# A change to a kernel

A Trainium2 kernel in Tile. Each change is traced through the code before it is run; then its result is given, and at the end why.

## The inputs

From the reference program:

~~~python
D_MODEL = 1024
BATCH = 1
SEQ = 512
DEPTH = 2
GRID_W = 64
D_GROUP = 256
N_GROUPS = 4
D_MIX = N_GROUPS * D_GROUP
HEAD_DIM = 64
CONV_A_WIDTH = 31
CONV_B_WIDTH = 3
SWA_Q_HEADS = D_GROUP // HEAD_DIM
SWA_KV_HEADS = 2
SWA_WINDOW = 128
SWA_BLOCK = 128
NA_HEADS = D_GROUP // HEAD_DIM
NA_KH_MAX = 8
NA_KW = 16
ROPE_THETA = 10000.0
EPS = 1e-6
NEG_INF = -1e30
SPLIT_SIZES = (
    D_GROUP, D_GROUP, D_GROUP,
    D_GROUP, D_GROUP, D_GROUP, D_GROUP,
    SWA_Q_HEADS * HEAD_DIM, SWA_KV_HEADS * HEAD_DIM,
    SWA_KV_HEADS * HEAD_DIM, D_GROUP,
    NA_HEADS * HEAD_DIM, NA_HEADS * HEAD_DIM,
    NA_HEADS * HEAD_DIM, D_GROUP,
)
D_IN = sum(SPLIT_SIZES)
POOL_GROUPS = 4
POOL_GROUP_DIM = D_MODEL // 16
POOL_WIDTH = POOL_GROUPS * POOL_GROUP_DIM
POOL_WINDOWS = (2, 4, 8, 16)
MLA_HEADS = 8
MLA_NOPE_DIM = D_MODEL // 16
MLA_ROPE_DIM = D_MODEL // 32
MLA_V_DIM = D_MODEL // 16
MLA_Q_RANK = 3 * D_MODEL // 8
MLA_KV_RANK = D_MODEL // 4
Q_BLOCK = 128
LRU_HEADS = 4
def setup_inputs(seed=0):
    out = dict(first_inputs(seed))
    for name, value in second_inputs(seed + 1).items():
        if name != "x":
            out[name + "_2"] = value
    return out
def setup_inputs(seed=0):
    import zlib
    import numpy as np
    out = dict(_drawn_inputs(seed))
    spreads = {}
    factors = {'conv_a_b': 4.096,
     'ln_a_g': 3.239,
     'ln_a_b': 8.0,
     'swa_sink': 8.0,
     'na_rpb': 8.0,
     'g_q_2': 8.0,
     'g_kv_2': 6.788,
     'b_lru_a_2': 48.336,
     'b_lru_x_2': 23.309,
     'b_gate_2': 8.0}
    for name, (base, spread) in spreads.items():
        noise = np.random.default_rng([zlib.crc32(name.encode()), seed]).standard_normal(out[name].shape)
        drawn = base * np.exp(spread * noise) if base else spread * noise
        out[name] = __import__('jax').numpy.asarray(drawn.astype(out[name].dtype))
    for name, factor in factors.items():
        out[name] = (out[name] * factor).astype(out[name].dtype)
    return out
~~~

## The kernel

This version passes the check below.

~~~python
from contextlib import ExitStack
import numpy as np
import concourse.bass as bass
import concourse.tile as tile
from concourse import mybir
from concourse._compat import with_exitstack
F32 = mybir.dt.float32
F32R = mybir.dt.float32r
I32 = mybir.dt.int32
AF = mybir.ActivationFunctionType
ALU = mybir.AluOpType
AX = mybir.AxisListType
PSUM = bass.MemoryType.PSUM
P = 128
S = 512
D = 1024
KD = D // P
DEPTH = 2
EPS = 1e-6
NEG = -1e30
FLOOR = -3.0e38
CH = 1024
WORK = 11
PROBS = 2
RAW, WBUF = 2, 2
AU, AV, AZ, BB, BC, BX, BZ, CQ, CK, CV, CZ, DQ, DK, DV, DZ = 0, 2, 4, 6, 8, 10, 12, 14, 16, 17, 18, 20, 22, 24, 26
SWA_ORDER = (0, 2, 1, 3)
_VECS = [
    ("norm_g", DEPTH, D), ("conv_a_b", DEPTH, 256), ("ln_a_g", DEPTH, 256), ("ln_a_b", DEPTH, 256),
    ("final_norm_g", 1, D), ("g_mix_2", DEPTH, D), ("pool_scale_2", DEPTH, 256), ("g_q_2", DEPTH, 384),
    ("g_kv_2", DEPTH, 256), ("conv_b_2", DEPTH, 256), ("b_lru_a_2", DEPTH, 256), ("b_lru_x_2", DEPTH, 256),
    ("lru_lambda_2", DEPTH, 256), ("b_gate_2", DEPTH, 3072), ("g_ffn_2", DEPTH, D), ("g_final_2", 1, D),
]
_CONVS = [("conv_a_w", DEPTH, 31), ("conv_b_w", DEPTH, 3), ("conv_w_2", DEPTH, 4)]
VCOL = {}
_n = 0
for _name, _l, _w in _VECS:
    VCOL[_name] = (_n, _w // P)
    _n += _l * _w // P
for _name, _l, _w in _CONVS:
    VCOL[_name] = (_n, 2 * _w)
    _n += _l * 2 * _w
NVEC = _n
@with_exitstack
def two_blocks(ctx: ExitStack, tc: tile.TileContext, g: dict):
    nc = tc.nc
    V, A, G, T = nc.vector, nc.scalar, nc.gpsimd, nc.tensor
    cst = ctx.enter_context(tc.tile_pool(name="cst", bufs=1))
    wp = ctx.enter_context(tc.tile_pool(name="wp", bufs=1))
    ap_ = ctx.enter_context(tc.tile_pool(name="act", bufs=1))
    ps = ctx.enter_context(tc.tile_pool(name="ps", bufs=1, space=PSUM))
    cnt = [0]
    def uniq(n):
        cnt[0] += 1
        return f"{n}_{cnt[0]}"
    def work(n="w", shape=(P, S), dt=F32):
        return ap_.tile(list(shape), dt, tag="work", name=uniq(n), bufs=WORK)
    def gate(n="g", shape=(P, S), dt=F32):
        return ap_.tile(list(shape), dt, tag="gate", name=uniq(n), bufs=16)
    def hl(n="hl", dt=F32R):
        return ap_.tile([P, S], dt, tag="hl", name=uniq(n), bufs=32)
    def small(n="s", dt=F32):
        return ap_.tile([P, 8], dt, tag="small", name=uniq(n), bufs=24)
    def mmps(n="mm"):
        return ps.tile([P, S], F32, tag="mm", name=uniq(n), bufs=3)
    def auxps(n="aux"):
        return ps.tile([P, S], F32, tag="aux", name=uniq(n), bufs=1)
    def scps(n="sc"):
        return ps.tile([P, S], F32, tag="sc", name=uniq(n), bufs=2)
    def tps(n="t"):
        return ps.tile([P, S], F32, tag="t", name=uniq(n), bufs=1)
    def ops(n="o"):
        return ps.tile([P, S], F32, tag="o", name=uniq(n), bufs=1)
    x = [ap_.tile([P, S], F32, tag=f"x{k}", name=f"x{k}", bufs=1) for k in range(KD)]
    vec = cst.tile([P, NVEC], F32, name="vec")
    nc.sync.dma_start(out=vec, in_=g["vec"])
    nc.sync.dma_start(out=x[0], in_=g["xT"][0:P, :])
    def col(name, l, c):
        o, w = VCOL[name]
        o += l * w + c
        return vec[:, o : o + 1]
    def const(name, shape, queue=nc.sync):
        t = cst.tile(list(shape), F32, name="c_" + name)
        queue.dma_start(out=t, in_=g[name])
        return t
    ones = cst.tile([P, P], F32, name="ones")
    G.memset(ones, 1.0)
    mean256 = cst.tile([P, P], F32, name="mean256")
    G.memset(mean256, 1.0 / 256)
    ident_r = cst.tile([P, P], F32R, name="ident_r")
    def split(src, hi, lo, scale=None, n=None):
        if scale is None:
            A.activation(hi, src, AF.Copy)
            V.tensor_tensor(lo, src, hi.bitcast(F32), op=ALU.subtract)
        else:
            A.activation(hi, src, AF.Copy, scale=scale)
            V.scalar_tensor_tensor(lo, src, scale, hi.bitcast(F32), op0=ALU.mult, op1=ALU.subtract)
    def split_tile(src, scale=None, n="h"):
        hi, lo = hl(n + "h"), hl(n + "l")
        split(src, hi, lo, scale)
        return hi, lo
    def weights(dram, kk, m):
        n = kk * m
        raw = wp.tile([P, CH], F32, tag="raw", name=uniq("raw"), bufs=RAW)
        nc.sync.dma_start(out=raw[:, :n], in_=dram)
        hi = wp.tile([P, CH], F32R, tag="whi", name=uniq("whi"), bufs=WBUF)
        lo = wp.tile([P, CH], F32R, tag="wlo", name=uniq("wlo"), bufs=WBUF)
        split(raw[:, :n], hi[:, :n], lo[:, :n])
        h = hi[:, :n].rearrange("p (k m) -> p k m", k=kk)
        l = lo[:, :n].rearrange("p (k m) -> p k m", k=kk)
        return h, l
    def mm3(out, terms):
        n = len(terms)
        for i, ((wh, wl), (xh, xl)) in enumerate(terms):
            T.matmul(out, lhsT=wh, rhs=xh, start=(i == 0), stop=False)
            T.matmul(out, lhsT=wh, rhs=xl, start=False, stop=False)
            T.matmul(out, lhsT=wl, rhs=xh, start=False, stop=(i == n - 1))
    def gemm(dram, xs, out=None, w=None):
        kk = len(xs)
        h, l = w or weights(dram, kk, P)
        out = mmps() if out is None else out
        mm3(out, [((h[:, k, :], l[:, k, :]), xs[k]) for k in range(kk)])
        return out
    def token_sums(parts):
        p = auxps("ss")
        for i, t in enumerate(parts):
            T.matmul(p, lhsT=ones, rhs=t, start=(i == 0), stop=(i == len(parts) - 1))
        ss, junk = small("ss"), work("pick")
        for b in range(4):
            V.tensor_tensor_reduce(out=junk[:, b * P : (b + 1) * P], in0=p[:, b * P : (b + 1) * P], in1=ident, scale=1.0,
                                   scalar=0.0, op0=ALU.mult, op1=ALU.add, accum_out=ss[:, b : b + 1])
        return ss[:, :4]
    def mean_eps(ss, n):
        v = small("v")[:, :4]
        V.tensor_scalar(v, ss, 1.0 / n, EPS, op0=ALU.mult, op1=ALU.add)
        return v
    def rsqrt(v):
        y, t = small("y")[:, :4], small("t")[:, :4]
        V.tensor_scalar(y.bitcast(I32), v.bitcast(I32), 1, None, op0=ALU.arith_shift_right)
        V.tensor_scalar(y.bitcast(I32), y.bitcast(I32), -1.0, float(0x5F3759DF), op0=ALU.mult, op1=ALU.add)
        for _ in range(3):
            V.tensor_tensor(t, y, y, op=ALU.mult)
            V.scalar_tensor_tensor(t, t, -0.5, v, op0=ALU.mult, op1=ALU.mult)
            V.scalar_tensor_tensor(y, t, 1.5, y, op0=ALU.add, op1=ALU.mult)
        return y
    def spread(y, n="rstd"):
        yh, yl = small("yh", dt=F32R)[:, :4], small("yl", dt=F32R)[:, :4]
        V.tensor_copy(yh, y)
        V.tensor_tensor(yl, y, yh.bitcast(F32), op=ALU.subtract)
        p = auxps("sp")
        for b in range(4):
            o = p[:, b * P : (b + 1) * P]
            T.matmul(o, lhsT=yh[:, b : b + 1].to_broadcast([P, P]), rhs=ident_r, start=True, stop=False)
            T.matmul(o, lhsT=yl[:, b : b + 1].to_broadcast([P, P]), rhs=ident_r, start=False, stop=True)
        r = ap_.tile([P, S], F32, tag="rstd", name=uniq(n), bufs=3)
        A.activation(r, p, AF.Copy)
        return r
    def rstd_of(parts, n):
        return spread(rsqrt(mean_eps(token_sums(parts), n)))
    class SumSq:
        def __init__(self, eng=G):
            self.acc, self.last, self.eng = None, None, eng
        def add(self, src, scale=1.0):
            sq = work("sq")
            A.activation(sq, src, AF.Square, scale=scale)
            if self.last is not None:
                if self.acc is None:
                    self.acc = self.last
                else:
                    new = work("sqa")
                    self.eng.tensor_tensor(new, self.acc, self.last, op=ALU.add)
                    self.acc = new
            self.last = sq
        def parts(self, at_once=False):
            if self.acc is None:
                return [self.last]
            if at_once:
                return [self.acc, self.last]
            new = work("sqa")
            V.tensor_tensor(new, self.acc, self.last, op=ALU.add)
            return [new]
    def transpose_into(out, in_):
        T.matmul(out, lhsT=in_, rhs=ident, is_transpose=True, start=True, stop=True)
    def rope(t, pm, cos, sin, out):
        rot = auxps("rot")
        T.matmul(rot, lhsT=pm, rhs=t, start=True, stop=True)
        a, b = work("ra"), work("rb")
        V.tensor_tensor(a, t, cos, op=ALU.mult)
        V.tensor_tensor(b, rot, sin, op=ALU.mult)
        V.tensor_tensor(out, a, b, op=ALU.add)
    class Probs:
        def __init__(self, keys):
            self.keys = keys
            self.off = [0]
            for b0, b1 in keys:
                self.off.append(self.off[-1] + (b1 - b0) * P)
        def rows(self, i):
            return self.p[:, self.off[i] : self.off[i + 1]]
        def block(self, i, b):
            o = self.off[i] + (b - self.keys[i][0]) * P
            return self.p[:, o : o + P]
        def softmax(self, score, mask_of, scale, sinks=None, norm=A):
            self.p = ap_.tile([P, 10 * P], F32, tag="prob", name=uniq("p"), bufs=PROBS)
            m, sm = small("m")[:, :4], small("sm")[:, :4]
            for i, (b0, b1) in enumerate(self.keys):
                sc = scps()
                n = (b1 - b0) * P
                score(sc[:, :n], i, b0, b1)
                V.tensor_tensor_reduce(out=self.rows(i), in0=sc[:, :n], in1=mask_of(i), scale=1.0, scalar=FLOOR,
                                       op0=ALU.add, op1=ALU.max, accum_out=m[:, i : i + 1])
                if i == 1:
                    yield
            nm = small("nm")[:, :4]
            if sinks is None:
                V.tensor_scalar(nm, m, -scale, None, op0=ALU.mult)
            else:
                V.tensor_scalar(nm, m, -scale, sinks[1], op0=ALU.mult, op1=ALU.min)
            yield
            for i in range(4):
                A.activation(self.rows(i), self.rows(i), AF.Exp, bias=nm[:, i : i + 1], scale=scale,
                             accum_out=sm[:, i : i + 1])
            if sinks is not None:
                es = small("es")[:, :4]
                A.activation(es, nm, AF.Exp, bias=sinks[0])
                V.tensor_tensor(sm, sm, es, op=ALU.add)
            rs = small("rs")[:, :4]
            V.reciprocal(rs, sm)
            for i in range(4):
                if norm is A:
                    A.activation(self.rows(i), self.rows(i), AF.Copy, scale=rs[:, i : i + 1])
                else:
                    V.tensor_scalar(self.rows(i), self.rows(i), rs[:, i : i + 1], None, op0=ALU.mult)
            yield
    def pv_blocks(pr, v, out):
        for i, (b0, b1) in enumerate(pr.keys):
            n = (b1 - b0) * P
            pt = tps()
            for b in range(b0, b1):
                transpose_into(pt[:, (b - b0) * P : (b - b0 + 1) * P], pr.block(i, b))
            pts = ap_.tile([P, S], F32, tag="pth", name=uniq("pt"), bufs=2)
            A.activation(pts[:, :n], pt[:, :n], AF.Copy)
            for b in range(b0, b1):
                T.matmul(out[:, i * P : (i + 1) * P], lhsT=v(b), rhs=pts[:, (b - b0) * P : (b - b0 + 1) * P],
                         start=(b == b0), stop=(b == b1 - 1))
            if i % 2:
                yield
    def pv_band(pr, v, out):
        for b in range(4):
            q0, q1 = max(b - 1, 0), min(b + 2, 4)
            w = (q1 - q0) * P
            pt = tps()
            for i in range(q0, q1):
                transpose_into(pt[:, (i - q0) * P : (i - q0 + 1) * P], pr.block(i, b))
            hi = ap_.tile([P, S], F32R, tag="pth", name=uniq("pth"), bufs=2)
            lo = ap_.tile([P, S], F32R, tag="ptl", name=uniq("ptl"), bufs=2)
            split(pt[:, :w], hi[:, :w], lo[:, :w])
            vv = v(b)
            seen = q1 if b in (0, 3) else b + 1
            T.matmul(out[:, q0 * P : seen * P], lhsT=vv, rhs=hi[:, : (seen - q0) * P], start=(b == 0), stop=False)
            if seen < q1:
                T.matmul(out[:, seen * P : q1 * P], lhsT=vv, rhs=hi[:, (seen - q0) * P : w], start=False, stop=False)
            T.matmul(out[:, q0 * P : q1 * P], lhsT=vv, rhs=lo[:, :w], start=False, stop=(b == 3))
            if b % 2:
                yield
    def gated(z_ps, R):
        z = work("z")
        V.tensor_tensor(z, z_ps, R, op=ALU.mult)
        t = work("tz")
        A.activation(t, z, AF.Tanh, scale=0.5)
        zz = work("zz")
        V.scalar_tensor_tensor(zz, t, 1.0, z, op0=ALU.add, op1=ALU.mult)
        return zz
    def scaled(p, R, n="e", alloc=work):
        t = alloc(n)
        V.tensor_tensor(t, p, R, op=ALU.mult)
        return t
    first_w = weights(g["w_in"][0, CQ], KD, P)
    for k in range(1, KD):
        nc.sync.dma_start(out=x[k], in_=g["xT"][k * P : (k + 1) * P, :])
    ident = const("ident", (P, P))
    sq = SumSq(V)
    xs = []
    for k in range(KD):
        xs.append(split_tile(x[k], col("norm_g", 0, k), "x"))
        sq.add(x[k])
    hvec = cst.tile([P, NVEC], F32, name="hvec")
    V.tensor_scalar(hvec, vec, 0.5, None, op0=ALU.mult)
    def hcol(name, l, c):
        o, w = VCOL[name]
        o += l * w + c
        return hvec[:, o : o + 1]
    A.activation(ident_r, ident, AF.Copy)
    R = rstd_of(sq.parts(), D)
    pm64 = const("pm64", (P, P))
    swa_mask = const("swa_mask", (P, 3 * P))
    sink = cst.tile([P, 2 * 4], F32, name="sink")
    nc.sync.dma_start(out=sink, in_=g["sink"].to_broadcast([P, 8]))
    nsink = cst.tile([P, 2 * 4], F32, name="nsink")
    V.tensor_scalar(nsink, sink, -1.0, None, op0=ALU.mult)
    pm32 = const("pm32", (P, P), nc.gpsimd)
    mla_mask = const("mla_mask", (P, 4 * P), nc.gpsimd)
    hvec = cst.tile([P, NVEC], F32, name="hvec")
    V.tensor_scalar(hvec, vec, 0.5, None, op0=ALU.mult)
    def hcol(name, l, c):
        o, w = VCOL[name]
        o += l * w + c
        return hvec[:, o : o + 1]
    A.activation(ident_r, ident, AF.Copy)
    R = rstd_of(sq.parts(), D)
    pm64 = const("pm64", (P, P))
    pm32 = const("pm32", (P, P))
    swa_mask = const("swa_mask", (P, 3 * P))
    mla_mask = const("mla_mask", (P, 4 * P))
    sink = cst.tile([P, 2 * 4], F32, name="sink")
    nc.gpsimd.dma_start(out=sink, in_=g["sink"].to_broadcast([P, 8]))
    nsink = cst.tile([P, 2 * 4], F32, name="nsink")
    V.tensor_scalar(nsink, sink, -1.0, None, op0=ALU.mult)
    class Side:
        def __init__(self, pieces):
            self.pieces, self.got = dict(pieces), {}
            self.order = [n for n, _ in pieces]
        def __getitem__(self, name):
            if name not in self.got:
                self.got[name] = self.pieces[name]()
            return self.got[name]
        def beside(self, main, steps, taps=(), per=0):
            taps = iter(taps)
            done = 0
            for n, _ in enumerate(main):
                while done < len(self.order) and done * steps <= n * len(self.order):
                    self[self.order[done]]
                    done += 1
                for _ in range(per):
                    next(taps, lambda: None)()
            for name in self.order:
                self[name]
    for l in range(DEPTH):
        cos, sin = hl("cos", F32), hl("sin", F32)
        nc.gpsimd.dma_start(out=cos, in_=g["cos64"])
        nc.gpsimd.dma_start(out=sin, in_=g["sin64"])
        def proj(c):
            return gemm(g["w_in"][l, c], xs)
        y = [None] * 8
        def finish_y(c, src):
            y[c] = split_tile(src, None, "y")
        def values(t, alloc, n):
            tp = tps()
            for b in range(4):
                transpose_into(tp[:, b * P : (b + 1) * P], t[:, b * P : (b + 1) * P])
            tp = tp.rearrange("p (b w) -> p b w", b=4)
            out = []
            for j in range(2):
                v = alloc(n)
                vv = v.rearrange("p (b w) -> p b w", b=4)
                split(tp[:, :, 64 * j : 64 * j + 64], vv[:, :, :64], vv[:, :, 64:])
                out.append(v)
            return out
        def queries(t, alloc, n):
            out = []
            for j in range(2):
                q = alloc(n)
                a, b = slice(64 * j, 64 * j + 64), slice(64 - 64 * j, 128 - 64 * j)
                split(t[a], q[a], q[b])
                out.append(q)
            return out
        def keys(t, alloc, n):
            kh = alloc(n)
            A.activation(kh, t, AF.Copy)
            out = [kh]
            for j in range(2):
                k = alloc(n)
                a, b = slice(64 * j, 64 * j + 64), slice(64 - 64 * j, 128 - 64 * j)
                V.tensor_tensor(k[a], t[a], kh[a].bitcast(F32), op=ALU.subtract)
                A.activation(k[b], t[a], AF.Copy)
                out.append(k)
            return out
        def band(i):
            return max(i - 1, 0), min(i + 2, 4)
        band_keys = [band(i) for i in range(4)]
        def scores(q, k, j):
            a = slice(64 * j, 64 * j + 64)
            def f(out, i, b0, b1):
                qi, bs = slice(i * P, (i + 1) * P), slice(b0 * P, b1 * P)
                T.matmul(out, lhsT=q[j][a, qi], rhs=k[0][a, bs], start=True, stop=False)
                T.matmul(out, lhsT=q[j][:, qi], rhs=k[1 + j][:, bs], start=False, stop=True)
            return f
        def swa_m(i):
            b0, b1 = band(i)
            return swa_mask[:, (b0 - i + 1) * P : (b1 - i + 1) * P]
        def halves(o, dst, rows):
            u = work("oh")
            A.activation(u[rows], o[64:], AF.Copy)
            V.tensor_tensor(dst[rows], o[:64], u[rows], op=ALU.add)
        def g32(n):
            return gate(n, dt=F32R)
        cq = []
        for c in range(2):
            t = scaled(gemm(g["w_in"][l, CQ + c], xs, w=first_w if l + c == 0 else None), R, "cq")
            r = work("cqr")
            rope(t, pm64, cos, sin, r)
            cq.append(queries(r, hl, "cqx"))
        t = scaled(proj(CK), R, "ck")
        r = work("ckr")
        rope(t, pm64, cos, sin, r)
        ck = keys(r, hl, "ckx")
        cv = values(scaled(proj(CV), R, "cv"), hl, "cvx")
        hc, taps = [], []
        def tap(acc, pad, c, k):
            V.scalar_tensor_tensor(acc, pad[:, k : k + S], hcol("conv_a_w", l, c * 31 + k), acc,
                                   op0=ALU.mult, op1=ALU.add)
        for c in range(2):
            v = scaled(proj(AV + c), R, "av")
            t = work("avt")
            A.activation(t, v, AF.Tanh, scale=0.5)
            u = scaled(proj(AU + c), R, "au")
            pad = ap_.tile([P, S + 30], F32, tag="pad", name=uniq("pad"), bufs=3)
            G.memset(pad[:, :15], 0.0)
            G.memset(pad[:, S + 15 :], 0.0)
            V.scalar_tensor_tensor(pad[:, 15 : S + 15], t, 1.0, u, op0=ALU.add, op1=ALU.mult)
            acc = ap_.tile([P, S], F32, tag="hc", name=uniq("hc"), bufs=2)
            V.tensor_scalar(acc, pad[:, 0:S], hcol("conv_a_w", l, c * 31), col("conv_a_b", l, c),
                            op0=ALU.mult, op1=ALU.add)
            for k in range(1, 31):
                taps.append(lambda acc=acc, pad=pad, c=c, k=k: tap(acc, pad, c, k))
            hc.append(acc)
        def swa(side):
            for c in range(2):
                ot = work("oc")
                for j in range(2):
                    h = 4 * l + SWA_ORDER[2 * c + j]
                    pr = Probs(band_keys)
                    yield from pr.softmax(scores(cq[c], ck, j), swa_m, 0.125, (sink[:, h : h + 1], nsink[:, h : h + 1]))
                    o = ops()
                    yield from pv_band(pr, lambda b: cv[j][:, b * P : (b + 1) * P], o)
                    halves(o, ot, slice(64 * j, 64 * j + 64))
                V.tensor_tensor(ot, ot, side["zc", c], op=ALU.mult)
                finish_y(4 + c, ot)
        def scaled_tiles(p, n):
            t = work(n)
            V.tensor_tensor(t.rearrange("p (j r c) -> p r j c", j=4, r=8), p.rearrange("p (r j c) -> p r j c", j=4, r=8),
                            R.rearrange("p (r j c) -> p r j c", j=4, r=8), op=ALU.mult)
            return t
        def na(side):
            for c in range(2):
                ot = work("od")
                for j in range(2):
                    mid, ends = side["bias", c][j]
                    pr = Probs(band_keys)
                    yield from pr.softmax(scores(side["dq", c], side["dk", c], j),
                                          lambda i: ends[:, :256] if i == 0 else ends[:, 256:] if i == 3 else mid[:, :384], 1.0)
                    o = ops()
                    dv = side["dv", c]
                    yield from pv_band(pr, lambda b: dv[j][:, b * P : (b + 1) * P], o)
                    halves(o, ot, slice(64 * j, 64 * j + 64))
                yt = work("yd")
                V.tensor_tensor(yt.rearrange("p (r j c) -> p r j c", j=4, r=8), ot.rearrange("p (j r c) -> p r j c", j=4, r=8),
                                side["zd", c].rearrange("p (r j c) -> p r j c", j=4, r=8), op=ALU.mult)
                finish_y(6 + c, yt)
        def biases(c):
            out = []
            for h in (2 * c, 2 * c + 1):
                mid, ends = gate("bmid"), gate("bends")
                nc.gpsimd.dma_start(out=mid[:, :384], in_=g["rpb"][l, h, :, :384])
                nc.gpsimd.dma_start(out=ends, in_=g["rpb"][l, h, :, 384:])
                out.append((mid, ends))
            return out
        def scaled_keys(c):
            t = scaled_tiles(proj(DK + c), "dkr")
            A.activation(t, t, AF.Copy, scale=0.125)
            return keys(t, g32, "dk")
        def conv_b(c):
            xb = scaled(proj(BX + c), R, "bx")
            cb = scaled(proj(BC + c), R, "bc")
            pad = ap_.tile([P, S + 30], F32, tag="pad", name=uniq("padb"), bufs=3)
            G.memset(pad[:, :1], 0.0)
            G.memset(pad[:, S + 1 : S + 2], 0.0)
            V.tensor_tensor(pad[:, 1 : S + 1], cb, xb, op=ALU.mult)
            return pad
        def gate_b(c):
            pad = side["xb", c]
            acc = work("convb")
            V.tensor_scalar(acc, pad[:, 0:S], col("conv_b_w", l, c * 3), None, op0=ALU.mult)
            for k in range(1, 3):
                V.scalar_tensor_tensor(acc, pad[:, k : k + S], col("conv_b_w", l, c * 3 + k), acc,
                                       op0=ALU.mult, op1=ALU.add)
            bg = scaled(proj(BB + c), R, "bb")
            V.tensor_tensor(bg, acc, bg, op=ALU.mult)
            return bg
        def finish_b(c):
            zz = gated(proj(BZ + c), R)
            V.tensor_tensor(zz, side["hb", c], zz, op=ALU.mult)
            finish_y(2 + c, zz)
        def layer_norm():
            for t in taps:
                t()
            mu = auxps("mu")
            for c in range(2):
                T.matmul(mu, lhsT=mean256, rhs=hc[c], start=(c == 0), stop=(c == 1))
            ssq = SumSq()
            for c in range(2):
                V.tensor_tensor(hc[c], hc[c], mu, op=ALU.subtract)
                ssq.add(hc[c])
            rl = rstd_of(ssq.parts(), 256)
            for c in range(2):
                V.tensor_tensor(hc[c], hc[c], rl, op=ALU.mult)
                t = work("lnt")
                A.activation(t, hc[c], AF.Tanh, bias=hcol("ln_a_b", l, c), scale=hcol("ln_a_g", l, c))
                V.tensor_scalar(hc[c], hc[c], hcol("ln_a_g", l, c), hcol("ln_a_b", l, c), op0=ALU.mult, op1=ALU.add)
                V.scalar_tensor_tensor(hc[c], t, 1.0, hc[c], op0=ALU.add, op1=ALU.mult)
        def finish_a(c):
            side["ln", 0]
            zz = gated(proj(AZ + c), R)
            V.tensor_tensor(zz, hc[c], zz, op=ALU.mult)
            finish_y(c, zz)
        made = {
            "zc": lambda c: gated(proj(CZ + c), R),
            "bias": biases,
            "dq": lambda c: queries(scaled_tiles(proj(DQ + c), "dq"), g32, "dq"),
            "dk": scaled_keys,
            "dv": lambda c: values(scaled_tiles(proj(DV + c), "dv"), g32, "dv"),
            "zd": lambda c: gated(proj(DZ + c), R),
            "xb": conv_b, "hb": gate_b, "yb": finish_b, "ya": finish_a, "ln": lambda c: layer_norm(),
        }
        order = ["zc0", "bias0", "dq0", "zc1", "dk0", "dv0", "xb0", "hb0", "yb0", "zd0", "bias1", "dq1", "dk1", "dv1", "ln0",
                 "xb1", "hb1", "zd1", "yb1", "ya0", "ya1"]
        side = Side([((n[:-1], int(n[-1])), lambda n=n: made[n[:-1]](int(n[-1]))) for n in order])
        taps = iter(taps)
        def attention():
            yield from swa(side)
            yield from na(side)
        side.beside(attention(), 8 * 5, taps, 2)
        sq = SumSq()
        last = l == DEPTH - 1
        sqf = SumSq() if last else None
        nxs = []
        for m in range(KD):
            p = gemm(g["w_out"][l, m], y)
            V.scalar_tensor_tensor(x[m], p, 0.5, x[m], op0=ALU.mult, op1=ALU.add)
            sq.add(x[m])
            if last:
                V.tensor_scalar(x[m], x[m], col("final_norm_g", 0, m), None, op0=ALU.mult)
                sqf.add(x[m])
                nxs.append(split_tile(x[m], col("g_mix_2", 0, m), "x"))
            else:
                nxs.append(split_tile(x[m], col("norm_g", l + 1, m), "x"))
        xs = nxs
        v1 = mean_eps(token_sums(sq.parts()), D)
        if not last:
            R = spread(rsqrt(v1))
        else:
            v2 = small("v2")[:, :4]
            V.tensor_scalar(v2, token_sums(sqf.parts()), 1.0 / D, None, op0=ALU.mult)
            V.scalar_tensor_tensor(v2, v1, EPS, v2, op0=ALU.mult, op1=ALU.add)
            R = spread(rsqrt(v2))
            R1 = spread(rsqrt(v1))
            for m in range(KD):
                V.tensor_tensor(x[m], x[m], R1, op=ALU.mult)
    o, w = VCOL["lru_lambda_2"]
    lam = vec[:, o : o + DEPTH * w]
    nl = DEPTH * w
    sp4 = cst.tile([P, nl], F32, name="sp4")
    t0, t1, t2, t3 = (cst.tile([P, nl], F32, name=f"spt{i}") for i in range(4))
    A.activation(t0, lam, AF.Abs)
    A.activation(t0, t0, AF.Exp, scale=-1.0)
    V.tensor_scalar(t1, t0, 2.0, None, op0=ALU.add)
    V.reciprocal(t1, t1)
    V.tensor_tensor(t1, t0, t1, op=ALU.mult)
    V.tensor_tensor(t2, t1, t1, op=ALU.mult)
    V.memset(t3, 1.0 / 19)
    for k in range(17, 0, -2):
        V.tensor_tensor(t3, t3, t2, op=ALU.mult)
        V.tensor_scalar(t3, t3, 1.0 / k, None, op0=ALU.add)
    V.tensor_tensor(t3, t3, t1, op=ALU.mult)
    V.tensor_scalar(t0, lam, -1.0, 0.0, op0=ALU.mult, op1=ALU.max)
    V.scalar_tensor_tensor(sp4, t3, 2.0, t0, op0=ALU.mult, op1=ALU.add)
    V.tensor_scalar(sp4, sp4, 4.0, None, op0=ALU.mult)
    invc = cst.tile([P, 2, 16], F32, name="invc")
    nc.gpsimd.dma_start(out=invc, in_=g["invc"])
    bd = {}
    for l in range(DEPTH):
        for n in ("w_pool_grp_2", "w_lru_a_2", "w_lru_x_2"):
            for c in range(2):
                if l == 0:
                    bd[n, c] = cst.tile([P, P], F32, name=f"bd_{n}_{c}")
                    G.memset(bd[n, c], 0.0)
    for l in range(DEPTH):
        for n in ("w_pool_grp_2", "w_lru_a_2", "w_lru_x_2"):
            for c in range(2):
                for j in range(2):
                    nc.gpsimd.dma_start(out=bd[n, c][64 * j : 64 * j + 64, 64 * j : 64 * j + 64], in_=g[n][l, 2 * c + j])
        def proj(c):
            return gemm(g["w_in_2"][l, c], xs)
        cos, sin = gate("cos"), gate("sin")
        nc.gpsimd.dma_start(out=cos, in_=g["cos32"])
        nc.gpsimd.dma_start(out=sin, in_=g["sin32"])
        ql, sqq = [], SumSq()
        for c in range(3):
            t = scaled(proj(2 + c), R, "ql")
            sqq.add(t)
            ql.append(split_tile(t, col("g_q_2", l, c), "q"))
        Rq = rstd_of(sqq.parts(), 384)
        kl, sqk = [], SumSq()
        for c in range(2):
            t = scaled(proj(5 + c), R, "kl")
            sqk.add(t)
            kl.append(t)
        Rk = rstd_of(sqk.parts(), 256)
        ckv = []
        for c in range(2):
            t = work("ckv")
            V.tensor_tensor(t, kl[c], Rk, op=ALU.mult)
            ckv.append(split_tile(t, col("g_kv_2", l, c), "c"))
        kr = scaled(proj(7), R, "kr")
        krr = work("krr")
        rope(kr, pm32, cos, sin, krr)
        v = []
        for tt in range(4):
            v.append(ap_.tile([P, S], F32, tag="hc", name=uniq("v"), bufs=2) if tt < 2 else hl("v", F32))
        vh, vl = weights(g["w_v"][l], 2, S)
        for tt in range(4):
            p = mmps("vps")
            mm3(p, [((ckv[k][0][:, tt * P : (tt + 1) * P], ckv[k][1][:, tt * P : (tt + 1) * P]), (vh[:, k, :], vl[:, k, :]))
                    for k in range(2)])
            A.activation(v[tt], p, AF.Copy)
        q, kt, qr = {}, {}, {}
        def qk(c):
            for j in range(2):
                q[2 * c + j], kt[2 * c + j] = gate("q"), gate("k")
            if c % 2 == 0:
                t = scaled(gemm(g["w_q"][l, 4 + c // 2], ql), Rq, "qr")
                qr[c // 2] = work("qrr")
                rope(t, pm32, cos, sin, qr[c // 2])
            for j in range(2):
                r0 = 64 * (c % 2) + 32 * j
                G.tensor_copy(q[2 * c + j][64:96], qr[c // 2][r0 : r0 + 32])
            p = gemm(g["w_q"][l, c], ql)
            for j in range(2):
                V.tensor_tensor(q[2 * c + j][0:64], p[64 * j : 64 * j + 64], Rq[64 * j : 64 * j + 64], op=ALU.mult)
            p = gemm(g["w_k"][l, c], ckv)
            for j in range(2):
                A.activation(kt[2 * c + j][0:64], p[64 * j : 64 * j + 64], AF.Copy)
                G.tensor_copy(kt[2 * c + j][64:96], krr[64:96])
        yo = []
        def mla(c):
            o = ops()
            for h in (2 * c, 2 * c + 1):
                def score(out, i, b0, b1):
                    T.matmul(out, lhsT=q[h][:96, i * P : (i + 1) * P], rhs=kt[h][:96, b0 * P : b1 * P], start=True, stop=True)
                pr = Probs([(0, i + 1) for i in range(4)])
                yield from pr.softmax(score, lambda i: mla_mask[:, (3 - i) * P :], 96 ** -0.5, norm=V)
                yield from pv_blocks(pr, lambda b: v[b][:, 64 * h : 64 * h + 64], o[64 * (h % 2) : 64 * (h % 2) + 64])
            ot = work("ot")
            A.activation(ot, o, AF.Copy)
            yo.append(split_tile(ot, None, "o"))
        ypool = {}
        def pool(c):
            pu = ap_.tile([P, S + 30], F32, tag="pad", name=uniq("padp"), bufs=3)
            G.memset(pu[:, :16], 0.0)
            V.tensor_tensor(pu[:, 16 : S + 16], proj(c), R, op=ALU.mult)
            cur = pu
            mixed = work("mixed")
            w = 1
            wins = (2, 4) if c == 0 else (8, 16)
            while w < wins[1]:
                nxt = ap_.tile([P, S + 30], F32, tag="pad", name=uniq("padd"), bufs=3)
                G.memset(nxt[:, :16], 0.0)
                V.tensor_tensor(nxt[:, 16 : S + 16], cur[:, 16 : S + 16], cur[:, 16 - w : S + 16 - w], op=ALU.add)
                cur = nxt
                w *= 2
                for j in range(2):
                    if w == wins[j]:
                        r0 = 64 * j
                        V.tensor_tensor(mixed[r0 : r0 + 64, 0:16], cur[r0 : r0 + 64, 16:32], invc[r0 : r0 + 64, c, :],
                                        op=ALU.mult)
                        V.tensor_scalar(mixed[r0 : r0 + 64, 16:], cur[r0 : r0 + 64, 32 : S + 16], 1.0 / w, None,
                                        op0=ALU.mult)
            V.tensor_tensor(mixed, mixed, pu[:, 16 : S + 16], op=ALU.subtract)
            p = auxps("pool")
            T.matmul(p, lhsT=bd["w_pool_grp_2", c], rhs=mixed, start=True, stop=True)
            t = work("yp")
            A.activation(t, p, AF.Copy, scale=col("pool_scale_2", l, c))
            ypool[c] = split_tile(t, None, "yp")
        ylru, lru = {}, {}
        def lru_in(c):
            pu = ap_.tile([P, S + 30], F32, tag="pad", name=uniq("padl"), bufs=3)
            G.memset(pu[:, :3], 0.0)
            V.tensor_tensor(pu[:, 3 : S + 3], proj(8 + c), R, op=ALU.mult)
            u = work("u")
            V.tensor_scalar(u, pu[:, 0:S], col("conv_w_2", l, c * 4), col("conv_b_2", l, c), op0=ALU.mult, op1=ALU.add)
            for k in range(1, 4):
                V.scalar_tensor_tensor(u, pu[:, k : k + S], col("conv_w_2", l, c * 4 + k), u, op0=ALU.mult, op1=ALU.add)
            p = auxps("ga")
            T.matmul(p, lhsT=bd["w_lru_a_2", c], rhs=u, start=True, stop=True)
            tr = work("tr")
            A.activation(tr, p, AF.Tanh, bias=hcol("b_lru_a_2", l, c), scale=0.5)
            p = auxps("gx")
            T.matmul(p, lhsT=bd["w_lru_x_2", c], rhs=u, start=True, stop=True)
            ti = work("ti")
            A.activation(ti, p, AF.Tanh, bias=hcol("b_lru_x_2", l, c), scale=0.5)
            V.scalar_tensor_tensor(ti, ti, 1.0, u, op0=ALU.add, op1=ALU.mult)
            V.tensor_scalar(tr, tr, 1.0, sp4[:, 2 * l + c : 2 * l + c + 1], op0=ALU.add, op1=ALU.mult)
            a = work("a")
            A.activation(a, tr, AF.Exp, scale=-1.0)
            A.activation(tr, tr, AF.Tanh)
            a2 = ap_.tile([P, S + 30], F32, tag="pad", name=uniq("a2"), bufs=3)[:, :S]
            A.activation(a2, a, AF.Square)
            V.scalar_tensor_tensor(a2, a2, 1.0, tr, op0=ALU.add, op1=ALU.mult)
            lru[c] = (a, a2, ti)
        def lru_scan():
            for c in range(2):
                a2 = lru[c][1]
                A.activation(a2, a2, AF.Sqrt, scale=0.25)
            for c in range(2):
                a, a2, ti = lru[c]
                V.tensor_tensor(ti, ti, a2, op=ALU.mult)
                V.tensor_tensor_scan(a2, a, ti, 0.0, op0=ALU.mult, op1=ALU.add)
                ylru[c] = split_tile(a2, None, "yl")
        tg1 = {}
        def gate_of(i, m, alloc):
            lg = scaled(proj(10 + 8 * i + m), R, "lg")
            t = alloc("tg")
            A.activation(t, lg, AF.Tanh, bias=hcol("b_gate_2", l, 8 * i + m), scale=0.5)
            return t
        def early_gate(m):
            tg1[m] = gate_of(1, m, gate)
        def heads():
            qk(0)
            yield
            qk(1)
            yield
            for c in range(4):
                for i, _ in enumerate(mla(c)):
                    yield
                    if i == 4 and c < 2:
                        qk(c + 2)
                        yield
        pieces = [(("pool", 0), lambda: pool(0)), (("pool", 1), lambda: pool(1)), (("lru", 0), lambda: lru_in(0)),
                  (("lru", 1), lambda: lru_in(1)), (("scan", 0), lru_scan)]
        pieces += [(("gate", m), lambda m=m: early_gate(m)) for m in range(KD)]
        Side(pieces).beside(heads(), 44)
        mg = []
        for m in range(KD):
            tg = {0: gate_of(0, m, work), 2: gate_of(2, m, work), 1: tg1[m]}
            h, lo = weights(g["w_br"][l, m], 8, P)
            acc = None
            for i, k0, ops_ in ((0, 0, ypool), (2, 6, ylru), (1, 2, yo)):
                p = mmps("br")
                mm3(p, [((h[:, k0 + k, :], lo[:, k0 + k, :]), ops_[k]) for k in range(len(ops_))])
                t = work("mgt")
                V.scalar_tensor_tensor(t, tg[i], 1.0, p, op0=ALU.add, op1=ALU.mult)
                if acc is None:
                    acc = t
                else:
                    V.tensor_tensor(acc, acc, t, op=ALU.add)
            hi, lo = gate("mh", dt=F32R), gate("ml", dt=F32R)
            split(acc, hi, lo)
            mg.append((hi, lo))
        sq = SumSq()
        hs = []
        for m in range(KD):
            p = gemm(g["w_out_2"][l, m], mg)
            V.scalar_tensor_tensor(x[m], p, 0.5, x[m], op0=ALU.mult, op1=ALU.add)
            sq.add(x[m])
            hs.append(split_tile(x[m], col("g_ffn_2", l, m), "h"))
        rf = rsqrt(mean_eps(token_sums(sq.parts()), D))
        V.tensor_tensor(rf, rf, rf, op=ALU.mult)
        Rf2 = spread(rf)
        sq = SumSq()
        nxs = []
        last = l == DEPTH - 1
        for qt in range(4):
            f = []
            for c in range(8):
                p = gemm(g["w_ff1_2"][l, 8 * qt + c], hs)
                t = work("relu")
                A.activation(t, p, AF.Relu)
                V.tensor_tensor(t, t, t, op=ALU.mult)
                hi, lo = gate("fh", dt=F32R), gate("fl", dt=F32R)
                split(t, hi, lo)
                f.append((hi, lo))
            for m in range(KD):
                p = gemm(g["w_ff2_2"][l, qt, m], f)
                t = work("ff")
                V.tensor_tensor(t, p, Rf2, op=ALU.mult)
                V.tensor_tensor(x[m], x[m], t, op=ALU.add)
                if qt == 3:
                    sq.add(x[m])
                    if last:
                        A.activation(x[m], x[m], AF.Copy, scale=col("g_final_2", 0, m))
                    else:
                        nxs.append(split_tile(x[m], col("g_mix_2", l + 1, m), "x"))
        xs = nxs
        R = rstd_of(sq.parts(l == DEPTH - 1), D)
    for m in range(KD):
        ot = work("out")
        (G if m % 4 == 1 else V).tensor_tensor(ot, x[m], R, op=ALU.mult)
        nc.sync.dma_start(out=g["out"][m * P : (m + 1) * P, :], in_=ot)
def _tiled(w, cols=None):
    n, k, e = w.shape
    return w.reshape(n, k // P, P, e // P, P).transpose(0, 3, 2, 1, 4)
def _rope_tables(half, copies):
    pos = np.arange(S, dtype=np.float32)
    d = 2 * half
    inv = (10000.0 ** (-np.arange(0, d, 2, dtype=np.float32).astype(np.float64) / d)).astype(np.float32)
    ang = (pos[:, None] * inv[None, :]).astype(np.float32).astype(np.float64)
    c, s = np.cos(ang).astype(np.float32).T, np.sin(ang).astype(np.float32).T
    return np.tile(c, (2 * copies, 1)), np.tile(s, (2 * copies, 1))
def _rotation(half):
    m = np.zeros((P, P), np.float32)
    for b in range(0, P, 2 * half):
        for i in range(half):
            m[b + half + i, b + i] = -1.0
            m[b + i, b + half + i] = 1.0
    return m
def _constants():
    out = {"ident": np.eye(P, dtype=np.float32), "pm64": _rotation(32), "pm32": _rotation(16)}
    out["cos64"], out["sin64"] = _rope_tables(32, 2)
    out["cos32"], out["sin32"] = _rope_tables(16, 4)
    q, k = np.arange(P)[:, None], np.arange(3 * P)[None, :] - P
    out["swa_mask"] = np.where(np.abs(k - q) <= 128, 0.0, NEG).astype(np.float32)
    k = np.arange(4 * P)[None, :] - 3 * P
    out["mla_mask"] = np.where(k <= q, 0.0, NEG).astype(np.float32)
    t = np.arange(16, dtype=np.float32) + 1
    inv = np.empty((P, 2, 16), np.float32)
    for i, w in enumerate((2, 4, 8, 16)):
        inv[64 * (i % 2) : 64 * (i % 2) + 64, i // 2] = (1.0 / np.minimum(t, w)).astype(np.float32)
    out["invc"] = inv
    return out
def _pack(a):
    cols = []
    for name, l, w in _VECS:
        cols.append(a[name].reshape(l * w // P, P).T)
    for name, l, w in _CONVS:
        cols.append(a[name].reshape(l, w, 2, P).transpose(3, 0, 2, 1).reshape(P, l * 2 * w))
    return np.concatenate(cols, axis=1)
def _layout(a):
    d = {"xT": a["x"][0].T, "vec": _pack(a)}
    heads = [64 * h + i for h in SWA_ORDER for i in range(64)]
    cols = np.arange(3584)
    cols[1792:2048] = 1792 + np.array(heads)
    cols[2304:2560] = 2304 + np.array(heads)
    d["w_in"] = _tiled(a["w_in"][:, :, cols])
    rows = np.arange(D)
    rows[512:768] = 512 + np.array(heads)
    d["w_out"] = _tiled(a["w_out"][:, rows, :])
    d["sink"] = a["swa_sink"].reshape(1, 8)
    pad = np.concatenate([a["na_rpb"], np.full((DEPTH, 4, 15, 1), NEG, np.float32)], axis=3)
    qr, qc = np.arange(P)[:, None] // 16, np.arange(P)[:, None] % 16
    rows, cols = [], []
    for j, tiles in ((1, (0, 1, 2)), (0, (0, 1)), (3, (2, 3))):
        key = np.concatenate([np.arange(P) + P * t for t in tiles])[None, :]
        kr, kc = key % P // 16, 16 * (key // P) + key % 16
        c0 = np.clip(16 * j + qc - 8, 0, 48)
        ok = (kc >= c0) & (kc < c0 + 16)
        rows.append(np.broadcast_to(kr - qr + 7, ok.shape))
        cols.append(np.where(ok, np.clip(kc - 16 * j - qc, -15, 15) + 15, 31))
    d["rpb"] = pad[:, :, np.concatenate(rows, axis=1), np.concatenate(cols, axis=1)]
    w = a["w_in_2"]
    d["w_in_2"] = _tiled(np.concatenate([w[..., :896], w[..., 896:928], w[..., 896:928], w[..., 896:928], w[..., 896:928],
                                         w[..., 928:]], axis=2))
    wq = a["w_q_up_2"].reshape(DEPTH, 384, 8, 96)
    d["w_q"] = _tiled(np.concatenate([wq[..., :64].reshape(DEPTH, 384, 512), wq[..., 64:].reshape(DEPTH, 384, 256)], axis=2))
    wk = a["w_kv_up_2"].reshape(DEPTH, 256, 8, 128)
    d["w_k"] = _tiled(wk[..., :64].reshape(DEPTH, 256, 512))
    d["w_v"] = wk[..., 64:].reshape(DEPTH, 2, P, 512).transpose(0, 2, 1, 3)
    d["w_br"] = _tiled(np.concatenate([a["w_pool_proj_2"], a["w_mla_o_2"], a["w_lru_proj_2"]], axis=1))
    d["w_out_2"] = _tiled(a["w_out_2"])
    d["w_ff1_2"] = _tiled(a["w_ff1_2"])
    d["w_ff2_2"] = a["w_ff2_2"].reshape(DEPTH, 4, 8, P, 8, P).transpose(0, 1, 4, 3, 2, 5)
    for n in ("w_pool_grp_2", "w_lru_a_2", "w_lru_x_2"):
        d[n] = a[n]
    d.update(_constants())
    return {n: np.ascontiguousarray(v) for n, v in d.items()}
def kernel(**inputs):
    import concourse.bacc as bacc
    from concourse.bass_utils import run_bass_kernel_spmd
    arrays = _layout({n: np.asarray(v) for n, v in inputs.items()})
    nc = bacc.Bacc("TRN2", target_bir_lowering=False, num_devices=1)
    g = {}
    for n, v in arrays.items():
        g[n] = nc.dram_tensor("in_" + n, v.shape, mybir.dt.from_np(v.dtype), kind="ExternalInput").ap()
    g["out"] = nc.dram_tensor("outT", (D, S), F32, kind="ExternalOutput").ap()
    with tile.TileContext(nc) as tc:
        two_blocks(tc, g)
    r = run_bass_kernel_spmd(nc, [{"in_" + n: v for n, v in arrays.items()}], core_ids=[0])
    return np.ascontiguousarray(r.results[0]["outT"].T)[None]
~~~

## The check

Each version is built for the chip and then run in the instruction-level simulator with its race detector on. The run must end, and the outputs must be finite and agree with the reference within bounds. A version can fail by a data race, a semaphore race, a deadlock, NaN or inf, wrong values, a read of memory that it has not written, or a refusal by the build. The simulator fills memory that was never written with NaN and refuses most reads of bytes that still belong to an earlier tile. Tile gives a tile its slot at its first write; tiles of one tag take their slots in the order in which the code first writes them, while other ready work may be reordered; a deadlock over slots is found when the kernel is built.

## Change 1, to the kernel above

~~~diff
--- before.py
+++ after.py
@@ -593,35 +593,33 @@
         cos, sin = gate("cos"), gate("sin")
         nc.gpsimd.dma_start(out=cos, in_=g["cos32"])
         nc.gpsimd.dma_start(out=sin, in_=g["sin32"])
+        kl, sqk = [], SumSq()
+        for c in range(2):
+            t = scaled(proj(5 + c), R, "kl")
+            sqk.add(t)
+            kl.append(t)
+        Rk = rstd_of(sqk.parts(), 256)
         ql, sqq = [], SumSq()
         for c in range(3):
             t = scaled(proj(2 + c), R, "ql")
             sqq.add(t)
             ql.append(split_tile(t, col("g_q_2", l, c), "q"))
         Rq = rstd_of(sqq.parts(), 384)
-        kl, sqk = [], SumSq()
-        for c in range(2):
-            t = scaled(proj(5 + c), R, "kl")
-            sqk.add(t)
-            kl.append(t)
-        Rk = rstd_of(sqk.parts(), 256)
         ckv = []
         for c in range(2):
-            t = work("ckv")
-            V.tensor_tensor(t, kl[c], Rk, op=ALU.mult)
-            ckv.append(split_tile(t, col("g_kv_2", l, c), "c"))
+            V.tensor_tensor(kl[c], kl[c], Rk, op=ALU.mult)
+            ckv.append(split_tile(kl[c], col("g_kv_2", l, c), "c"))
         kr = scaled(proj(7), R, "kr")
         krr = work("krr")
         rope(kr, pm32, cos, sin, krr)
-        v = []
-        for tt in range(4):
-            v.append(ap_.tile([P, S], F32, tag="hc", name=uniq("v"), bufs=2) if tt < 2 else hl("v", F32))
-        vh, vl = weights(g["w_v"][l], 2, S)
-        for tt in range(4):
-            p = mmps("vps")
-            mm3(p, [((ckv[k][0][:, tt * P : (tt + 1) * P], ckv[k][1][:, tt * P : (tt + 1) * P]), (vh[:, k, :], vl[:, k, :]))
-                    for k in range(2)])
-            A.activation(v[tt], p, AF.Copy)
+        v = [ap_.tile([P, S], F32, tag="hc", name=uniq("v"), bufs=2) if tt < 2 else hl("v", F32) for tt in range(4)]
+        def values():
+            vh, vl = weights(g["w_v"][l], 2, S)
+            for tt in range(4):
+                ts = slice(tt * P, (tt + 1) * P)
+                p = mmps("vps")
+                mm3(p, [((ckv[k][0][:, ts], ckv[k][1][:, ts]), (vh[:, k, :], vl[:, k, :])) for k in range(2)])
+                A.activation(v[tt], p, AF.Copy)
         q, kt, qr = {}, {}, {}
         def qk(c):
             for j in range(2):
@@ -723,21 +721,23 @@
             return t
         def early_gate(m):
             tg1[m] = gate_of(1, m, gate)
+        pieces = [(("pool", c), lambda c=c: pool(c)) for c in range(2)] + [(("lru", c), lambda c=c: lru_in(c)) for c in range(2)]
+        pieces += [(("scan", 0), lru_scan)]
+        pieces += [(("gate", m), lambda m=m: early_gate(m)) for m in range(KD)]
+        side = Side(pieces)
         def heads():
-            qk(0)
-            yield
-            qk(1)
-            yield
             for c in range(4):
                 for i, _ in enumerate(mla(c)):
                     yield
                     if i == 4 and c < 2:
                         qk(c + 2)
                         yield
-        pieces = [(("pool", 0), lambda: pool(0)), (("pool", 1), lambda: pool(1)), (("lru", 0), lambda: lru_in(0)),
-                  (("lru", 1), lambda: lru_in(1)), (("scan", 0), lru_scan)]
-        pieces += [(("gate", m), lambda m=m: early_gate(m)) for m in range(KD)]
-        Side(pieces).beside(heads(), 44)
+        side["pool", 0]
+        values()
+        qk(0)
+        side["lru", 0]
+        qk(1)
+        side.beside(heads(), 42)
         mg = []
         for m in range(KD):
             tg = {0: gate_of(0, m, work), 2: gate_of(2, m, work), 1: tg1[m]}
~~~

### Trace

1. The hunks, in order.
 - Layer loop, block 2: the `kl` chain (`scaled`, `sqk`, `Rk`) moves ahead of the `ql` chain. Tags: work, rstd (3), small, mm, aux, raw/whi/wlo.
 - `ckv` work tiles vanish. `kl[c]` is scaled in place and then split into hl tiles.
 - The `v` list becomes a comprehension over the same tags (hc 2, hl), and the w_v matmuls move into `values()`.
 - `pieces` and `side` are built before `heads`. `heads` loses its `qk(0)`, `qk(1)` and two yields.
 - New issue order: `side["pool", 0]`, `values()`, `qk(0)`, `side["lru", 0]`, `qk(1)`, then `side.beside(heads(), 42)`. This touches tags pad (3), work (11), hl (32), gate (16).

2. The `kl` move: are values still defined before use? `scaled(proj(5 + c), R, "kl")` needs `R` and `xs`, both present at the top of the loop. `Rk` is read at the `ckv` loop, after both chains. Rstd tiles live are `R`, `Rk`, `Rq`: three, equal to bufs=3, as before. On the last trip of block 1, `R1` is a fourth request, but its readers and the earlier R's readers do not wait on `Rk`, and `R1` is finished with once the x[m] multiplies run. Closed.

3. `V.tensor_tensor(kl[c], kl[c], Rk, op=ALU.mult)` writes over its own input. `sqk.add(t)` read `kl[c]` earlier through the Square, and that result fed `Rk`, so the overwrite follows every old read by data. Input and output coincide exactly element for element, in fp32 SBUF, which is legal for VectorE. Closed.

4. Work slots while `kl` waits: `kl[0]`, `kl[1]` are held through the ql chain. That chain adds a ql tile, up to four square or sum tiles and, later, the pick tile `junk`. The peak is about 7 against 11. Closed.

5. `values()` rebinds a name used by an inner function of the block 1 loop. That loop's `Side` has already forced all its pieces ("for name in self.order: self[name]"), so no later call reaches the old signature. `v[tt]` is first written by `A.activation(v[tt], p, AF.Copy)`, and `values()` is called before any `mla` piece reads `v[b]`. Writer precedes reader in the code. Closed.

6. `side["pool", 0]` before `values()`: `pool` reads `bd`, `invc`, `R` and `vec`, all loaded above, and `hl` tiles for `ypool[0]` take two slots. Live hl then: xs 16, ql 6, ckv 4, ypool[0] 2, and later v 2, so 30 of 32. No first write is blocked there.

7. Pad slots in `pool(0)`, wins (2, 4). `pu` is written first and is read last by "V.tensor_tensor(mixed, mixed, pu[:, 16 : S + 16], op=ALU.subtract)". The loop runs for w=1 and w=2, giving nxt1 and nxt2. At nxt2's first write, pu, nxt1 and nxt2 are live: 3 of 3. All three are free when the pool piece ends. Fits.

8. Pad slots in `lru_in(0)`, now issued before `qk(1)`. It takes `pu` (freed after the four conv taps) and `a2 = ap_.tile([P, S + 30], F32, tag="pad", ..., bufs=3)[:, :S]`. `a2` is stored with "lru[c] = (a, a2, ti)". Its last uses are in `lru_scan`: the Sqrt, the multiply, the scan into `a2`, and "ylru[c] = split_tile(a2, None, "yl")". So one pad slot stays taken until the scan piece's split has read it.

9. What `beside` issues next. The order list is pool0, pool1, lru0, lru1, scan, gates. At n=0, `done * steps <= 0` admits pool0 (already in `got`). Next comes pool1 at n=4 (42 <= 13*4), then lru0 from `got`, lru1, and scan. Therefore `pool(1)` is traced after `lru_in(0)` and before `lru_scan`. In the earlier order both pools preceded both lru pieces, so the peak there was a2_0, pu_1, a2_1: three.

10. Pad slots in `pool(1)`, wins (8, 16), with a2_0 held. `pu` takes slot two. The first trip (w=1): nxt1 takes slot three, reading `pu`. The second trip (w=2): nxt2 needs a slot while its own instruction reads nxt1, `pu` is still needed by the final subtract, and a2_0 is still needed by the scan. That is four live tiles on three slots. Later trips would ask the same.

11. Can a slot free itself by reordering? `pu` cannot: its last read takes `mixed`, written from the w=8 and w=16 tiles, which come after nxt2. nxt1 cannot: its reader is the instruction waiting for the slot. That leaves a2_0. Its Sqrt, multiply and scan depend only on lru_in(0)'s tiles and might run early. Its release also needs `split_tile(a2, None, "yl")`, whose `hi` and `lo` are tag hl. First writes within a tag follow code order, and `ypool[1] = split_tile(t, None, "yp")` takes its hl pair earlier in the code than `ylru[0]`. `ypool[1]` needs the matmul on `mixed`, which needs nxt2. The cycle is: nxt2 waits for a2_0's release, that waits for ylru[0]'s first write, that waits behind ypool[1], and that waits for nxt2. Nothing inside the cycle depends on timing.

12. Remaining places. The `heads` change removes two yields and steps become 42, which only shifts placement. `qk(0)` and `qk(1)` take four q and four k gate tiles with cos and sin: 10 of 16. No operand in the moved code changes engine or memory.

13. Weighing: the in-place `kl` write and the moved `values()` close by data order. The pad tag carries four simultaneously needed tiles on three slots in the first block 2 layer, on every schedule, and the only possible release is locked behind hl order. The forecast is a slot deadlock, found when the kernel is built.

Verdict before the run: it deadlocks (chance of passing: 4 in 100).

### Result

The version deadlocked.

~~~text
DeadlockException: Deadlock detected!
Tile padd_1271_5588 (needed by I-5589, InstMemset from kernel.py::664) is waiting for a slot of tag 'pad' of pool 'act' (bufs=3); all of that tag's slots are held by a2_1233_5446, padd_1270_5585, padp_1264_5550.
Tile mm_1320_5744 (needed by I-5745, InstMatmult from kernel.py::115) is waiting for a slot of tag 'mm' of pool 'ps' (bufs=3); all of that tag's slots are held by mm_1285_5620, mm_1294_5648, mm_1298_5666.
Tile raw_1384_5986 (needed by I-5987, InstDMACopy from kernel.py::105) is waiting for a slot of tag 'raw' of pool 'wp' (bufs=2); all of that tag's slots are held by raw_1361_5895, raw_1370_5921.
Tile whi_1362_5897 (needed by I-5899, InstActivation from kernel.py::93) is waiting for a slot of tag 'whi' of pool 'wp' (bufs=2); all of that tag's slots are held by whi_1318_5740, whi_1358_5879.
Tile o_1331_5797 (needed by I-5843, InstMatmult from kernel.py::243) is waiting for a slot of tag 'o' of pool 'ps' (bufs=1); all of that tag's slots are held by o_1246_5490.
Tile t_1351_5860 (needed by I-5861, InstMatmult from kernel.py::183) is waiting for a slot of tag 't' of pool 'ps' (bufs=1); all of that tag's slots are held by t_1349_5851.
Tile pt_1350_5855 (needed by I-5856, InstActivation from kernel.py::241) is waiting for a slot of tag 'pth' of pool 'act' (bufs=2); all of that tag's slots are held by pt_1346_5841, pt_1348_5847.
If the tiles on a line above must be live at the same time, raise bufs= for their tag or give some of them another tag.
  line 883, in kernel: with tile.TileContext(nc) as tc:
~~~

## Trying a fix

Steps 10 and 11 found this fault: padd_1271_5588 is nxt2 of pool(1), while a2_1233_5446 from lru_in(0), padd_1270_5585 (nxt1) and padp_1264_5550 (pu) hold all three pad slots. The repair must issue pool(1) before lru_in(0); one line does that and keeps the early lru piece.

~~~diff
--- before.py
+++ after.py
@@ -736,4 +736,5 @@
         values()
         qk(0)
+        side["pool", 1]
         side["lru", 0]
         qk(1)
~~~

Both pools now release their pad tiles before a2_0 exists, and lru_in(1) needs a2_0, pu and a2_1, which is three. The risk is hl: xs 16, ql 6, ckv 4, v 2 and ypool 4 fill all 32. Then yo[0] and ylru wait for qk(3) to release ql and ckv. qk(3) takes no hl or work tile, and its eight q and k pairs fit 16 gate slots once cos and sin are free, so that wait should end. Chance of passing: 87 in 100.

The patched version passed the check.

The run confirms that one added line ends the deadlock; the patched version was not run on a chip. It cures the fault for the check and gives up no part of the change, keeping `side["lru", 0]` before `qk(1)`. "must issue" is too strong: another tag for `a2`, untested, would break the cycle too. "needs a2_0, pu and a2_1, which is three" is false: `pu` is last read before `a2_1` is written, so two. "Both pools now release their pad tiles before a2_0 exists" claims more than the order gives: it only puts the first write of every `pad` tile of `pool(1)` ahead of that of `a2_0`, so none of them has to wait for `a2_0` to be released, and that is enough.

## Why change 1 failed

The deciding rule comes from the check's description: tiles of one tag are first written in code order. Here it holds `ylru[0]` behind `ypool[1]` in `hl`, so `lru_scan` cannot release `a2` while `pool(1)` is blocked. The message does not print this link. Before the change, the order of `pieces` put both pools ahead of `lru_in(0)`, so no `a2` lived while a pool needed all three `pad` slots.

On a chip. The build stops while the instructions are being ordered, so no program exists and nothing reaches a chip.

The trace in hindsight. The forecast was right; steps 10 and 11 decided it. Step 9 is wrong in "so the peak there was a2_0, pu_1, a2_1: three": `pu` of `lru_in(1)` has its last reads in the taps that build `u`, which come before its `a2`, so that pair of pieces needs only two at once. The three come from `pu`, `cur` and `nxt` in each pool. Step 10 says that nxt2 needs a slot "while its own instruction reads nxt1", and step 11 says of nxt1 "its reader is the instruction waiting for the slot"; the message gives an InstMemset, which reads nothing, and the reader is the add behind it. The message lists `a2_1233_5446` among the holders of `pad`, which agrees with the conclusion of step 11 that reordering does not free `a2`. The failing and patched versions share the edits of steps 2 to 5, so the pass bears out what those steps conclude, for the check.

To carry over. When pieces that share a slot tag are reordered, count the tiles that outlive their piece (here `a2`, read in `lru_scan`) together with the peak inside each piece now issued before their last read, and check whether that last read's own output tiles queue behind the blocked piece.
